# A change to a kernel

A Trainium2 kernel in Tile. Each change is traced through the code before it is run; then its result is given, and at the end why.

## The inputs

From the reference program:

~~~python
D_MODEL = 1024
BATCH = 1
SEQ = 1024
DEPTH = 1
CHUNK = 64
BLOCK_Q = 128
SB_HEADS = 8
SB_HEAD_DIM = 64
SB_WIDTH = SB_HEADS * SB_HEAD_DIM
DIFF_HEADS = 4
DIFF_HEAD_DIM = 64
DIFF_WIDTH = DIFF_HEADS * 2 * DIFF_HEAD_DIM
REL_BUCKETS = 32
REL_MAX_DIST = 128
D_FF = 4 * D_MODEL
N_BRANCHES = 2
IN_COLS = 3 * SB_WIDTH + 3 * DIFF_WIDTH + N_BRANCHES * D_MODEL
NORM_EPS = 1e-6
kernel_name = "hybrid_stickbreak_diffattn_block"
_drawn_inputs = setup_inputs
def setup_inputs(seed: int = 0) -> dict:
    key = jax.random.key(seed)
    ks = jax.random.split(key, 20)
    f32 = jnp.float32
    def w(k, shape, fan_in):
        return jax.random.normal(k, shape, f32) * (fan_in ** -0.5)
    def gain(k, shape):
        return 1.0 + 0.02 * jax.random.normal(k, shape, f32)
    return {
        "x": jax.random.normal(ks[0], (BATCH, SEQ, D_MODEL), f32),
        "w_in": w(ks[1], (DEPTH, D_MODEL, IN_COLS), D_MODEL),
        "w_sb_out": w(ks[2], (DEPTH, SB_WIDTH, D_MODEL), SB_WIDTH),
        "w_diff_out": w(ks[3], (DEPTH, DIFF_WIDTH, D_MODEL), DIFF_WIDTH),
        "w_o": w(ks[4], (DEPTH, D_MODEL, D_MODEL), D_MODEL),
        "lambda_q1": 0.1 * jax.random.normal(ks[5], (DEPTH, DIFF_HEAD_DIM), f32),
        "lambda_k1": 0.1 * jax.random.normal(ks[6], (DEPTH, DIFF_HEAD_DIM), f32),
        "lambda_q2": 0.1 * jax.random.normal(ks[7], (DEPTH, DIFF_HEAD_DIM), f32),
        "lambda_k2": 0.1 * jax.random.normal(ks[8], (DEPTH, DIFF_HEAD_DIM), f32),
        "w_subln": gain(ks[9], (DEPTH, 2 * DIFF_HEAD_DIM)),
        "rel_bias": 0.5 * jax.random.normal(ks[10], (REL_BUCKETS, DIFF_HEADS), f32),
        "g_pre_mix": gain(ks[11], (DEPTH, D_MODEL)),
        "g_post_mix": gain(ks[12], (DEPTH, D_MODEL)),
        "g_pre_mlp": gain(ks[13], (DEPTH, D_MODEL)),
        "g_post_mlp": gain(ks[14], (DEPTH, D_MODEL)),
        "w_up": w(ks[15], (DEPTH, D_MODEL, D_FF), D_MODEL),
        "w_down": w(ks[16], (DEPTH, D_FF, D_MODEL), D_FF),
    }
def setup_inputs(seed=0):
    import zlib
    import numpy as np
    out = dict(_drawn_inputs(seed))
    spreads = {}
    factors = {'lambda_q1': 64.0,
     'w_subln': 4.401,
     'g_post_mix': 10.551,
     'g_pre_mlp': 12.679,
     'g_post_mlp': 18.233}
    for name, (base, spread) in spreads.items():
        noise = np.random.default_rng([zlib.crc32(name.encode()), seed]).standard_normal(out[name].shape)
        drawn = base * np.exp(spread * noise) if base else spread * noise
        out[name] = __import__('jax').numpy.asarray(drawn.astype(out[name].dtype))
    for name, factor in factors.items():
        out[name] = (out[name] * factor).astype(out[name].dtype)
    return out
~~~

## The kernel

This version passes the check below.

~~~python
from contextlib import ExitStack
from functools import partial
import concourse.bass as bass
import concourse.tile as tile
from concourse import mybir
from concourse.masks import make_identity
from concourse._compat import with_exitstack
F32 = mybir.dt.float32
F32R = mybir.dt.float32r
AF = mybir.ActivationFunctionType
ALU = mybir.AluOpType
PSUM = bass.MemoryType.PSUM
DRAM = bass.MemoryType.DRAM
P = 128
S = 1024
D = 1024
NK = D // P
NT = S // P
HALF = 512
N_SB = 4
N_DIFF = 4
DH = 64
SCALE = DH ** -0.5
EPS = 1e-6
ROOT = D ** -0.5
LAM_INIT = 0.2
BIG = 3.0e38
NREL = 1152
DFF = 4096
NF = DFF // P
ORDER = (3, 1, 2, 0)
GATES = [range(0, 2), range(2, 2), range(2, 4), range(4, 4), range(4, 6), range(6, 6), range(6, 8), range(8, 8)]
SBQ, SBK, DFQ, DFK, GATE = 0, 4, 12, 16, 24
@with_exitstack
def hybrid_block_kernel(
    ctx: ExitStack,
    tc: tile.TileContext,
    x: bass.AP,
    w_in: bass.AP,
    w_v: bass.AP,
    w_mix: bass.AP,
    w_o: bass.AP,
    w_up: bass.AP,
    w_down: bass.AP,
    lam4: bass.AP,
    w_subln: bass.AP,
    rel_bias: bass.AP,
    onehot: bass.AP,
    g_cols: bass.AP,
    g_rows: bass.AP,
    out: bass.AP,
):
    nc = tc.nc
    cpool = ctx.enter_context(tc.tile_pool(name="cpool", bufs=1))
    stream = ctx.enter_context(tc.tile_pool(name="stream", bufs=2))
    big = ctx.enter_context(tc.tile_pool(name="big", bufs=16))
    dram = ctx.enter_context(tc.tile_pool(name="dram", bufs=1, space=DRAM))
    ps = ctx.enter_context(tc.tile_pool(name="ps", bufs=1, space=PSUM))
    def acc_tile(name):
        return ps.tile([P, HALF], F32, tag="acc", name=name, bufs=2)
    def tr_tile(name):
        return ps.tile([P, HALF], F32, tag="tr", name=name, bufs=2)
    turn = [0]
    def any_tile(name, tags=("acc", "sc", "av")):
        turn[0] += 1
        return ps.tile([P, HALF], F32, tag=tags[turn[0] % len(tags)], name=name, bufs=2)
    def f32(ap):
        return ap.bitcast(F32)
    def big_tile(name, dt=F32R):
        return big.tile([P, S], dt, tag="big", name=name)
    def big_pair(name):
        return big.tile([P, 2, HALF], F32R, tag="big", name=name)
    def tmp_tile(name):
        return stream.tile([P, HALF], F32, tag="tmp", name=name, bufs=1)
    def load_split(src, name, hi=None, lo=None):
        raw = stream.tile([P, S], F32, tag="raw", name=f"raw_{name}")
        nc.sync.dma_start(out=raw, in_=src)
        if hi is None:
            hi = stream.tile([P, S], F32R, tag="w", name=f"hi_{name}", bufs=4)
            lo = stream.tile([P, S], F32R, tag="w", name=f"lo_{name}", bufs=4)
        nc.scalar.copy(hi, raw)
        nc.vector.tensor_tensor(lo, raw, f32(hi), op=ALU.subtract)
        return hi, lo
    def mean_square(x, junk, accum):
        nc.scalar.activation(junk, x, AF.Square, scale=ROOT, accum_out=accum)
    def rstd_of(ms, pool, name):
        r = pool.tile([P, 1], F32, tag="rstd", name=f"rstd_{name}", bufs=4)
        if len(ms) == 1:
            nc.gpsimd.tensor_scalar(r, ms[0], EPS, 0.0, op0=ALU.add, op1=ALU.add)
        else:
            nc.gpsimd.tensor_scalar(r, ms[0], ms[1], EPS, op0=ALU.add, op1=ALU.add)
        nc.gpsimd.tensor_tensor(r, r, neg_half, op=ALU.pow)
        return r
    ident = cpool.tile([P, P], F32, name="ident")
    make_identity(nc, ident)
    neg_half = cpool.tile([P, 1], F32, name="neg_half")
    nc.gpsimd.memset(neg_half, -0.5)
    ones = cpool.tile([P, P], F32R, name="ones")
    nc.gpsimd.memset(f32(ones), 1.0)
    y_dram = [dram.tile([P, 2, S], F32, name=f"y_dram{u}") for u in range(N_SB + N_DIFF)]
    gate_dram = dram.tile([2 * NK, P, S], F32, name="gate_dram")
    x2_dram = dram.tile([S, D], F32, name="x2_dram")
    h_dram = [[dram.tile([P, 4, HALF], F32, name=f"h_dram{j}{c}") for c in range(2)] for j in range(2)]
    s_dram = {
        name: [dram.tile([P, 2, HALF], F32, name=f"s_dram{name}{i}") for i in range(NF // 4)]
        for name in ("A11", "A12", "A22", "S1", "S2", "S3", "S4")
    }
    bias_dram = dram.tile([N_DIFF, NREL], F32, name="bias_dram")
    bias_rows = dram.tile([N_DIFF, P, NREL], F32, name="bias_rows")
    g_pre_mix = cpool.tile([P, NK], F32, name="g_pre_mix")
    subln = cpool.tile([P, 1], F32, name="subln")
    def load_constants():
        nc.sync.dma_start(out=g_pre_mix, in_=g_cols)
        nc.sync.dma_start(out=subln, in_=w_subln)
        nc.vector.tensor_scalar_mul(subln, subln, 1.0 - LAM_INIT)
    with ExitStack() as actx:
        pa = actx.enter_context(tc.tile_pool(name="pa", bufs=2))
        h_hi = [big_tile(f"h_hi{k}") for k in range(NK)]
        h_lo = [big_tile(f"h_lo{k}") for k in range(NK)]
        def normalised(c):
            xs = []
            for t in range(4 * c, 4 * c + 4):
                if t == 6:
                    last = pa.tile([P, 2, D], F32, tag="v", name="x_67", bufs=3)
                if t < 6:
                    xt = pa.tile([P, D], F32, tag="big_s" if t < 4 else "kh", name=f"x_{t}", bufs=4)
                else:
                    xt = last[:, t - 6, :]
                nc.sync.dma_start(out=xt, in_=x[t * P:(t + 1) * P, :])
                junk = pa.tile([P, D], F32, tag="bias", name=f"junk_{t}", bufs=1)
                ssq = pa.tile([P, 1], F32, tag="ssq", name=f"ssq_{t}", bufs=4)
                mean_square(xt, junk, ssq)
                r = rstd_of([ssq], pa, f"x{t}")
                nc.vector.tensor_scalar_mul(xt, xt, r)
                xs.append(xt)
            return xs
        def transpose_h(c, xs):
            for k in range(NK):
                tr = any_tile(f"trx_{c}_{k}", ("tr", "sc", "av"))
                for j in range(4):
                    nc.tensor.transpose(tr[:, j * P:(j + 1) * P], xs[j][:, k * P:(k + 1) * P], ident)
                cs = slice(c * HALF, (c + 1) * HALF)
                g = g_pre_mix[:, k:k + 1]
                nc.scalar.activation(h_hi[k][:, cs], tr, AF.Copy, scale=g)
                nc.vector.scalar_tensor_tensor(
                    h_lo[k][:, cs], tr, g, f32(h_hi[k][:, cs]), op0=ALU.mult, op1=ALU.subtract
                )
        early = {}
        def project(blk, name, done):
            w_hi, w_lo = early.pop(name, None) or load_split(w_in[blk], name)
            for c in range(2):
                acc = acc_tile(f"acc_{name}_{c}")
                cs = slice(c * HALF, (c + 1) * HALF)
                for k in range(NK):
                    ks = slice(k * P, (k + 1) * P)
                    nc.tensor.matmul(acc, w_hi[:, ks], h_hi[k][:, cs], start=(k == 0), stop=False)
                    nc.tensor.matmul(acc, w_hi[:, ks], h_lo[k][:, cs], start=False, stop=False)
                    nc.tensor.matmul(acc, w_lo[:, ks], h_hi[k][:, cs], start=False, stop=(k == NK - 1))
                done(c, cs, acc)
                yield
        LO, HI = slice(0, DH), slice(DH, P)
        def project_q(blk, name, scale, qs):
            qs += [pa.tile([P, S], F32R, tag="qs", name=f"qs_{name}_{a}", bufs=4) for a in range(2)]
            def done(c, cs, acc):
                for a, (own, other) in enumerate(((LO, HI), (HI, LO))):
                    nc.scalar.activation(qs[a][own, cs], acc[own], AF.Copy, scale=scale)
                    nc.vector.scalar_tensor_tensor(
                        qs[a][other, cs], acc[own], scale, f32(qs[a][own, cs]),
                        op0=ALU.mult, op1=ALU.subtract,
                    )
            yield from project(blk, name, done)
        def project_k(blk, name, kh, kl):
            kh += [pa.tile([P, S], F32R, tag="kh", name=f"kh_{name}_{a}", bufs=4) for a in range(2)]
            kl += [pa.tile([P, S], F32R, tag="kl", name=f"kl_{name}_{a}", bufs=4) for a in range(2)]
            def done(c, cs, acc):
                for a, own in enumerate((LO, HI)):
                    nc.scalar.copy(kh[a][own, cs], acc[own])
                    nc.vector.tensor_tensor(kl[a][own, cs], acc[own], f32(kh[a][own, cs]), op=ALU.subtract)
            yield from project(blk, name, done)
            for a, (own, other) in enumerate(((LO, HI), (HI, LO))):
                nc.sync.dma_start(out=f32(kh[a][other]), in_=f32(kh[a][own]))
                nc.sync.dma_start(out=f32(kl[a][other]), in_=f32(kl[a][own]))
        def project_v(grp, name, diff, vs):
            parts = early.pop(name, None) or [load_split(w_v[2 * grp + i], f"{name}_{i}") for i in range(2)]
            vs += [pa.tile([P, NT, 2 * P], F32R, tag="v", name=f"v_{name}_{u}", bufs=3) for u in range(2)]
            for t in range(NT):
                acc = any_tile(f"acc_{name}_{t}") if name == "sbv0" else acc_tile(f"acc_{name}_{t}")
                ts = slice(t * P, (t + 1) * P)
                for k in range(NK):
                    w_hi, w_lo = parts[k // 4]
                    ks = slice((k % 4) * 256, (k % 4 + 1) * 256)
                    nc.tensor.matmul(acc[:, :256], h_hi[k][:, ts], w_hi[:, ks], start=(k == 0), stop=False)
                    nc.tensor.matmul(acc[:, :256], h_hi[k][:, ts], w_lo[:, ks], start=False, stop=False)
                    nc.tensor.matmul(acc[:, :256], h_lo[k][:, ts], w_hi[:, ks], start=False, stop=(k == NK - 1))
                for u in range(2):
                    src = acc[:, u * P:(u + 1) * P]
                    if diff:
                        hi, lo = vs[u][:, t, 0:P], vs[u][:, t, P:2 * P]
                    else:
                        v4 = vs[u][:, t, :].rearrange("p (a l d) -> p a l d", a=2, l=2)
                        hi, lo = v4[:, :, 0, :], v4[:, :, 1, :]
                        src = src.rearrange("p (a d) -> p a d", a=2)
                    nc.scalar.copy(hi, src)
                    nc.vector.tensor_tensor(lo, src, f32(hi), op=ALU.subtract)
                if t % 2:
                    yield
        def scores(qs, kh, kl, qt, c0, c1, name):
            z = ps.tile([P, HALF], F32, tag="sc", name=name, bufs=2)
            q = qs[:, qt * P:(qt + 1) * P]
            nc.tensor.matmul(z[:, :c1 - c0], q, kh[:, c0:c1], start=True, stop=False)
            nc.tensor.matmul(z[:, :c1 - c0], q, kl[:, c0:c1], start=False, stop=True)
            return z[:, :c1 - c0]
        def score_tile(qt, name):
            if qt < 4:
                return pa.tile([P, HALF], F32, tag="small_s", name=name, bufs=4)
            return pa.tile([P, S], F32, tag="big_s", name=name, bufs=4)
        def chunks(n):
            return [(c, min(c + HALF, n)) for c in range(0, n, HALF)]
        def transposed(w, j, name):
            for g in range(j + 1):
                tr = tr_tile(f"tr_{name}_{g}")
                cols = [(2 * g, 0), (2 * g, 1)]
                cols += [(2 * g + 1, 0), (2 * g + 1, 1)] if g < j else [(2 * g + 1, 1)]
                for i, (kb, qi) in enumerate(cols):
                    nc.tensor.transpose(
                        tr[:, i * P:(i + 1) * P], w[qi][:, kb * P:(kb + 1) * P], ident
                    )
                n = len(cols) * P
                hi = pa.tile([P, HALF], F32R, tag="wt_hi", name=f"wth_{name}_{g}", bufs=2)
                lo = pa.tile([P, HALF], F32R, tag="wt_lo", name=f"wtl_{name}_{g}", bufs=2)
                nc.scalar.copy(hi[:, :n], tr[:, :n])
                nc.vector.tensor_tensor(lo[:, :n], tr[:, :n], f32(hi[:, :n]), op=ALU.subtract)
                yield 2 * g, slice(0, 256), hi[:, 0:256], lo[:, 0:256]
                if g < j:
                    yield 2 * g + 1, slice(0, 256), hi[:, 256:512], lo[:, 256:512]
                else:
                    yield 2 * g + 1, slice(P, 256), hi[:, 256:384], lo[:, 256:384]
        def finish_sb(u, a, j, w, v):
            av = ps.tile([P, HALF], F32, tag="av", name=f"av_{u}_{a}_{j}", bufs=2)
            for kb, qc, hi, lo in transposed(w, j, f"sb{u}_{a}_{j}"):
                st = v[:, kb, a * P:(a + 1) * P]
                nc.tensor.matmul(av[:, qc], st, hi, start=(kb == 0), stop=False)
                nc.tensor.matmul(av[:, qc], st, lo, start=False, stop=(kb == 2 * j + 1))
            part = pa.tile([P, 256], F32, tag="part", name=f"part_{u}_{a}_{j}", bufs=4)[LO]
            nc.scalar.copy(part, av[HI, 0:256])
            nc.vector.tensor_tensor(part, av[LO, 0:256], part, op=ALU.add)
            yt = pa.tile([P, 2, 256], F32R, tag="yt", name=f"yt_{u}_{a}_{j}")
            nc.scalar.copy(yt[LO, 0, :], part)
            nc.vector.tensor_tensor(yt[LO, 1, :], part, f32(yt[LO, 0, :]), op=ALU.subtract)
            nc.sync.dma_start(
                out=y_dram[u][a * DH:(a + 1) * DH, :, j * 256:(j + 1) * 256], in_=f32(yt[LO])
            )
        def steps_sb(u, qs, kh, kl, v):
            for a in range(2):
                for j in ORDER:
                    w = []
                    for qt in (2 * j, 2 * j + 1):
                        nk = (qt + 1) * P
                        name = f"{u}_{a}_{qt}"
                        beta, rest = score_tile(qt, f"beta_{name}"), score_tile(qt, f"rest_{name}")
                        for c0, c1 in chunks(nk):
                            z = scores(qs[a], kh[a], kl[a], qt, c0, c1, f"z_{name}_{c0}")
                            nc.scalar.activation(rest[:, c0:c1], z, AF.Sigmoid, scale=-1.0)
                            last_sigmoid[0] = nc.scalar.activation(beta[:, c0:c1], z, AF.Sigmoid)
                        dg = slice(nk - P, nk)
                        for tl, fill in ((rest, 1.0), (beta, 0.0)):
                            nc.gpsimd.affine_select(
                                tl[:, dg], tl[:, dg], pattern=[[-1, P]], compare_op=ALU.is_gt,
                                fill=fill, base=0, channel_multiplier=1,
                            )
                        back = rest[:, nk - 1::-1]
                        nc.vector.tensor_tensor_scan(back, back, back, 1.0, op0=ALU.mult, op1=ALU.bypass)
                        nc.vector.tensor_tensor(
                            beta[:, :nk - 1], beta[:, :nk - 1], rest[:, 1:nk], op=ALU.mult
                        )
                        w.append(beta)
                    yield 4 * j + 3, partial(finish_sb, u, a, j, w, v)
        def finish_diff(h, j, w, v):
            av = ps.tile([P, HALF], F32, tag="av", name=f"avd_{h}_{j}", bufs=2)[:, 0:256]
            for kb, qc, hi, lo in transposed(w, j, f"df{h}_{j}"):
                nc.tensor.matmul(av[:, qc], v[:, kb, 0:P], hi, start=(kb == 0), stop=False)
                nc.tensor.matmul(av[:, qc], v[:, kb, 0:P], lo, start=False, stop=False)
                nc.tensor.matmul(av[:, qc], v[:, kb, P:2 * P], hi, start=False, stop=(kb == 2 * j + 1))
            yt, sq, r, w = (
                pa.tile([P, 256], F32, tag="part", name=f"{n}_{h}_{j}", bufs=4) for n in ("y", "sq", "r", "w")
            )
            nc.scalar.copy(yt, av)
            nc.scalar.activation(sq, yt, AF.Square)
            both = pa.tile([P, 2, 256], F32R, tag="yt", name=f"sqp_{h}_{j}")
            nc.scalar.copy(both[:, 0, :], sq)
            nc.vector.tensor_tensor(both[:, 1, :], sq, f32(both[:, 0, :]), op=ALU.subtract)
            ss = ps.tile([P, HALF], F32, tag="av", name=f"ss_{h}_{j}", bufs=2)[:, 0:256]
            nc.tensor.matmul(ss, ones, both[:, 0, :], start=True, stop=False)
            nc.tensor.matmul(ss, ones, both[:, 1, :], start=False, stop=True)
            nc.vector.tensor_scalar(sq, ss, 1.0 / P, EPS, op0=ALU.mult, op1=ALU.add)
            nc.scalar.activation(r, sq, AF.Ln)
            nc.scalar.activation(r, r, AF.Exp, scale=-0.5)
            nc.vector.tensor_mul(sq, sq, r)
            nc.vector.scalar_tensor_tensor(w, sq, -0.5, r, op0=ALU.mult, op1=ALU.mult)
            nc.vector.scalar_tensor_tensor(w, w, 1.5, r, op0=ALU.add, op1=ALU.mult)
            nc.vector.scalar_tensor_tensor(yt, yt, subln, w, op0=ALU.mult, op1=ALU.mult)
            both = pa.tile([P, 2, 256], F32R, tag="yt", name=f"yp_{h}_{j}")
            nc.scalar.copy(both[:, 0, :], yt)
            nc.vector.tensor_tensor(both[:, 1, :], yt, f32(both[:, 0, :]), op=ALU.subtract)
            nc.sync.dma_start(out=y_dram[N_SB + h][:, :, j * 256:(j + 1) * 256], in_=f32(both))
        def steps_diff(h, qs, kh, kl, v):
            bias = pa.tile([P, S], F32, tag="bias", name=f"bias_{h}", bufs=1)
            nc.sync.dma_start(
                out=bias, in_=bass.AP(bias_rows.tensor, h * P * NREL + P - 1, [[NREL - 1, P], [1, S]])
            )
            nc.gpsimd.memset(bias[0:DH, S - DH:S], BIG)
            for j in ORDER:
                w = []
                for qt in (2 * j, 2 * j + 1):
                    nk = (qt + 1) * P
                    probs = []
                    sums = pa.tile([P, 2], F32, tag="sums", name=f"sums_{h}_{qt}", bufs=4)
                    for m in range(2):
                        name = f"{h}_{m}_{qt}"
                        s = score_tile(qt, f"s_{name}")
                        low = None
                        for c0, c1 in chunks(nk):
                            z = scores(qs[m], kh[m], kl[m], qt, c0, c1, f"z_{name}_{c0}")
                            prev, low = low, pa.tile([P, 1], F32, tag="low", name=f"low_{name}_{c0}", bufs=6)
                            nc.vector.tensor_tensor_reduce(
                                out=s[:, c0:c1], in0=z, in1=bias[:, S - nk + c0:S - nk + c1],
                                scale=1.0, scalar=BIG if prev is None else prev,
                                op0=ALU.add, op1=ALU.min, accum_out=low,
                            )
                        e = nc.scalar.activation(
                            s[:, :nk], s[:, :nk], AF.Exp, bias=low, scale=-1.0,
                            accum_out=sums[:, m:m + 1],
                        )
                        after_sigmoids(e)
                        probs.append(s)
                    nc.vector.reciprocal(sums, sums)
                    nc.vector.tensor_mul(sums[:, 1:2], sums[:, 1:2], lam)
                    p1, p2 = probs
                    nc.vector.tensor_scalar_mul(p2[:, :nk], p2[:, :nk], sums[:, 1:2])
                    nc.vector.scalar_tensor_tensor(
                        p1[:, :nk], p1[:, :nk], sums[:, 0:1], p2[:, :nk], op0=ALU.mult, op1=ALU.subtract
                    )
                    w.append(p1)
                yield 4 * j + 3, partial(finish_diff, h, j, w, v)
        last_sigmoid = [None]
        def after(ins, first):
            tc.add_manual_dep(
                ins.ins, first.ins.name,
                mybir.DependencyInfo(mybir.DependencyClass.NoSync, mybir.DependencyReason.DATA),
                reason="one activation table at a time",
            )
        tables = []
        def after_sigmoids(ins):
            after(ins, tables[0])
        def setup_bias():
            tbl = pa.tile([32, N_DIFF], F32, tag="tbl", name="tbl", bufs=1)
            nc.sync.dma_start(out=tbl, in_=rel_bias)
            for c in range(3):
                cs = slice(c * 384, (c + 1) * 384)
                oh = pa.tile([32, 384], F32, tag="wt_hi" if c < 2 else "wt_lo", name=f"oh_{c}")
                nc.sync.dma_start(out=oh, in_=onehot[:, cs])
                bp = acc_tile(f"bp_{c}")
                nc.tensor.matmul(bp[:N_DIFF, :384], tbl, oh, start=True, stop=True)
                bvec = pa.tile([N_DIFF, 384], F32, tag="yt", name=f"bvec_{c}")
                nc.vector.tensor_scalar_mul(bvec, bp[:N_DIFF, :384], -1.0)
                nc.sync.dma_start(out=bias_dram[:, cs], in_=bvec)
            for h in range(N_DIFF):
                nc.sync.dma_start(out=bias_rows[h], in_=bias_dram[h:h + 1, :].broadcast_to([P, NREL]))
        def setup_lam():
            l4 = pa.tile([P, 4, DH], F32, tag="big_s", name="l4", bufs=4)
            nc.sync.dma_start(out=l4, in_=lam4.broadcast_to([P, 4, DH]))
            dots = cpool.tile([P, 2], F32, name="dots")
            prod = pa.tile([P, 2, DH], F32, tag="small_s", name="prod", bufs=4)
            nc.vector.tensor_mul(prod, l4[:, 0:2], l4[:, 2:4])
            nc.vector.reduce_sum(dots, prod, axis=mybir.AxisListType.X)
            after_sigmoids(nc.scalar.activation(dots, dots, AF.Exp))
            lam = cpool.tile([P, 1], F32, name="lam")
            nc.vector.tensor_tensor(lam, dots[:, 0:1], dots[:, 1:2], op=ALU.subtract)
            nc.vector.tensor_scalar_add(lam, lam, LAM_INIT)
            return lam
        def gate(b):
            def done(c, cs, acc):
                gt = tmp_tile(f"gt_{b}_{c}")
                nc.any.tensor_copy(gt, acc)
                nc.sync.dma_start(out=gate_dram[b, :, cs], in_=gt)
            yield from project(GATE + b, f"gate{b}", done)
        vs, operands = {}, {}
        def prepare(u):
            h = u % N_SB
            qblk, kblk, scale, name, diff = (
                (SBQ, SBK, SCALE, "sb", False) if u < N_SB else (DFQ, DFK, -SCALE, "df", True)
            )
            qs, kh, kl = [], [], []
            yield from project_q(qblk + h, f"{name}q{h}", scale, qs)
            yield from project_k(kblk + h, f"{name}k{h}", kh, kl)
            if u % 2 == 0:
                pair = []
                yield from project_v(u // 2, f"{name}v{h}", diff, pair)
                vs[u], vs[u + 1] = pair
            operands[u] = (qs, kh, kl, vs[u])
        n_units = N_SB + N_DIFF
        def fill(u, gates):
            if u + 1 < n_units:
                yield from prepare(u + 1)
            for b in gates:
                yield from gate(b)
        xs = normalised(0)
        load_constants()
        early["sbq0"] = load_split(w_in[SBQ], "sbq0")
        transpose_h(0, xs)
        early["sbk0"] = load_split(w_in[SBK], "sbk0")
        qs, kh, kl, pair = [], [], [], []
        parts = [project_q(SBQ, "sbq0", SCALE, qs), project_k(SBK, "sbk0", kh, kl), project_v(0, "sbv0", False, pair)]
        early["sbv0"] = [
            load_split(
                w_v[i], f"sbv0_{i}", *(pa.tile([P, S], F32R, tag=n, name=f"{n}_sbv0_{i}", bufs=4) for n in ("qs", "kl"))
            ) for i in range(2)
        ]
        xs = normalised(1)
        next(parts[0])
        for i in (1, 2, 2):
            next(parts[i])
        transpose_h(1, xs)
        for part in parts:
            for _ in part:
                pass
        operands[0] = (qs, kh, kl, pair[0])
        vs[1] = pair[1]
        setup_bias()
        waiting = None
        for u in range(n_units):
            if u == N_SB:
                tables.append(nc.scalar.preload_act_table_set("natural_log_exp_and_others"))
                after(tables[0], last_sigmoid[0])
                lam = setup_lam()
            filler, done, cost = fill(u, GATES[u]), 0, 0
            size = 2 * len(GATES[u]) + (0 if u + 1 == n_units else 4 if u % 2 == 0 else 8)
            total = 36 * (2 if u < N_SB else 1)
            for weight, finish in (steps_sb(u, *operands[u]) if u < N_SB else steps_diff(u - N_SB, *operands[u])):
                if waiting is not None:
                    waiting()
                waiting = finish
                cost += weight
                while done * total < cost * size:
                    next(filler, None)
                    done += 1
            for _ in filler:
                pass
        waiting()
        for b in range(GATES[-1].stop, 2 * NK):
            for _ in gate(b):
                pass
        def load_gate(b, i):
            g = pa.tile([P, S], F32, tag="big_s", name=f"g_{b}_{i}", bufs=4)
            nc.sync.dma_start(out=g, in_=gate_dram[i * NK + b])
            nc.scalar.activation(g, g, AF.Sigmoid)
            return g
        y = []
        for u in range(N_SB + N_DIFF):
            if u < 6:
                tag = ("qs", "kh", "kl")[u % 3]
                parts = [pa.tile([P, S], F32R, tag=tag, name=f"y{u}_{p}", bufs=4) for p in range(2)]
            else:
                both = pa.tile([P, 2, S], F32R, tag="v", name=f"y{u}", bufs=3)
                parts = [both[:, p, :] for p in range(2)]
            for p in range(2):
                nc.sync.dma_start(out=f32(parts[p]), in_=y_dram[u][:, p, :])
            y.append(parts)
        m_hi = [[None] * (NK // 2), [None] * (NK // 2)]
        m_lo = [[None] * (NK // 2), [None] * (NK // 2)]
        for b in range(NK):
            w_hi, w_lo = load_split(w_mix[b], f"mix{b}")
            g = [load_gate(b, i) for i in range(2)]
            accs = [[any_tile(f"mix{b}_{i}_{c}") for c in range(2)] for i in range(2)]
            for k in range(NK):
                i, ks = k // 4, slice(k * P, (k + 1) * P)
                y_hi, y_lo = y[k]
                for st, mv, first, last in ((w_hi, y_hi, True, False), (w_hi, y_lo, False, False), (w_lo, y_hi, False, True)):
                    for c in range(2):
                        cs = slice(c * HALF, (c + 1) * HALF)
                        nc.tensor.matmul(
                            accs[i][c], st[:, ks], mv[:, cs],
                            start=(first and k % 4 == 0), stop=(last and k % 4 == 3),
                        )
            for c in range(2):
                cs = slice(c * HALF, (c + 1) * HALF)
                if b % 2 == 0:
                    m_hi[c][b // 2] = big_pair(f"m_hi{c}_{b}")
                    m_lo[c][b // 2] = big_pair(f"m_lo{c}_{b}")
                hi, lo = m_hi[c][b // 2][:, b % 2, :], m_lo[c][b // 2][:, b % 2, :]
                for i in range(2):
                    nc.vector.tensor_mul(g[i][:, cs], accs[i][c], g[i][:, cs])
                m = g[0][:, cs]
                nc.vector.tensor_add(m, m, g[1][:, cs])
                nc.scalar.copy(hi, m)
                nc.vector.tensor_tensor(lo, m, f32(hi), op=ALU.subtract)
    pb = ctx.enter_context(tc.tile_pool(name="pb", bufs=2))
    def page(name, shape=None, dt=F32R):
        return pb.tile(shape or [P, S], dt, tag="page", name=name, bufs=24)
    def pair_page(name, dt=F32R):
        return page(name, [P, 2, HALF], dt)
    def wide(name, dt=F32):
        return stream.tile([P, 2, HALF], dt, tag="w", name=name, bufs=4)
    def tmp_tile(name):
        return pb.tile([P, HALF], F32, tag="tmp", name=name, bufs=2)
    def row(name, shape=None):
        return pb.tile(shape or [P, S], F32, tag="row", name=name, bufs=4)
    def raw_tile(name, shape=None):
        return stream.tile(shape or [P, S], F32, tag="raw", name=f"raw_{name}")
    def split(hi, lo, raw):
        nc.scalar.copy(hi, raw)
        nc.vector.tensor_tensor(lo, raw, f32(hi), op=ALU.subtract)
    def bank(tag, name):
        return ps.tile([P, HALF], F32, tag=tag, name=name, bufs=2)
    BANKS = ("acc", "sc", "av", "tr")
    wo = []
    for k in range(NK):
        parts = (page(f"wo_hi{k}"), page(f"wo_lo{k}")) if k > 1 else ()
        wo.append(load_split(w_o[k * P:(k + 1) * P, :], f"wo{k}", *parts))
    def load_row(i, tile_):
        nc.sync.dma_start(out=tile_, in_=g_rows[i:i + 1, :].broadcast_to([P, D]))
        return tile_
    g_post, g_pre = (load_row(i, page(f"grow{i}", [P, D], F32)) for i in range(2))
    hb = {}
    def h_pages(name, make):
        hb[name] = [(make(f"h{name}{q}_hi"), make(f"h{name}{q}_lo")) for q in range(2)]
    def split_h(name, q, raw):
        split(*hb[name][q], raw)
    def h_block(j, c, q):
        return h_dram[j][c][:, 2 * q:2 * q + 2, :]
    def finish_tile(t):
        c, tt = t // 4, t % 4
        ts = slice(tt * P, (tt + 1) * P)
        accs = [any_tile(f"o_{t}_{n}") for n in range(2)]
        for k in range(NK):
            hi, lo = wo[k]
            mh, ml = m_hi[c][k // 2][:, k % 2, ts], m_lo[c][k // 2][:, k % 2, ts]
            for st, mv, first, last in ((mh, hi, True, False), (mh, lo, False, False), (ml, hi, False, True)):
                for n in range(2):
                    nc.tensor.matmul(
                        accs[n], st, mv[:, n * HALF:(n + 1) * HALF],
                        start=(first and k == 0), stop=(last and k == NK - 1),
                    )
        if t == NT - 1:
            load_h()
        xt, o = row(f"xr_{t}"), row(f"or_{t}")
        nc.sync.dma_start(out=xt, in_=x[t * P:(t + 1) * P, :])
        s2 = pb.tile([P, 2], F32, tag="ssq", name=f"s2_{t}", bufs=4)
        for n in range(2):
            mean_square(accs[n], o[:, n * HALF:(n + 1) * HALF], s2[:, n:n + 1])
        r = rstd_of([s2[:, 0:1], s2[:, 1:2]], pb, f"o{t}")
        for n in range(2):
            ns = slice(n * HALF, (n + 1) * HALF)
            nc.vector.tensor_mul(o[:, ns], accs[n], g_post[:, ns])
        nc.vector.scalar_tensor_tensor(xt, o, r, xt, op0=ALU.mult, op1=ALU.add)
        ssq = pb.tile([P, 1], F32, tag="ssq1", name=f"sx_{t}", bufs=4)
        mean_square(xt, o, ssq)
        nc.scalar.dma_start(out=x2_dram[t * P:(t + 1) * P, :], in_=xt)
        r = rstd_of([ssq], pb, f"x2{t}")
        nc.vector.scalar_tensor_tensor(o, xt, r, g_pre, op0=ALU.mult, op1=ALU.mult)
        for j in range(2):
            tr = tr_tile(f"trh_{t}_{j}")
            for i in range(4):
                k = 4 * j + i
                nc.tensor.transpose(tr[:, i * P:(i + 1) * P], o[:, k * P:(k + 1) * P], ident)
            if t == NT - 1:
                for q in range(2):
                    nc.scalar.copy(hraw[j, 1, q][:, :, LATE], tr[:, q * 256:(q + 1) * 256].rearrange("p (k t) -> p k t", k=2))
                continue
            ht = tmp_tile(f"ht_{t}_{j}")
            nc.scalar.copy(ht, tr)
            nc.scalar.dma_start(out=h_dram[j][c][:, :, ts], in_=ht.rearrange("p (k t) -> p k t", k=4))
    UP = NF // 2
    AHEAD = 4
    def raw_up(f, name):
        raw = raw_tile(name)
        nc.sync.dma_start(out=raw, in_=w_up[f])
        return raw
    def split_f0(n, raw):
        hi, lo = page(f"wa_hi{n}"), page(f"wa_lo{n}")
        split(hi, lo, raw)
        return hi, lo
    EARLY, LATE = slice(0, HALF - P), slice(HALF - P, HALF)
    hraw = {}
    def load_h():
        for q in range(2):
            for j, c in ((0, 1), (0, 0), (1, 1), (1, 0)):
                make = wide if q == 0 else pair_f32 if c else row_pair
                hraw[j, c, q] = make(f"hraw{j}{c}{q}")
                cs = EARLY if c else slice(0, HALF)
                nc.sync.dma_start(out=hraw[j, c, q][:, :, cs], in_=h_block(j, c, q)[:, :, cs])
    def pair_f32(name):
        return pair_page(name, F32)
    def row_pair(name):
        return row(name, [P, 2, HALF])
    def sums(n, s1):
        f0, f1 = (raw_up(2 * n + i, f"up{n}_{i}") for i in range(2))
        wa = None if n < AHEAD else split_f0(n, f0)
        a11, a12, a21, a22 = (f[:, i * HALF:(i + 1) * HALF] for f in (f0, f1) for i in range(2))
        nc.gpsimd.tensor_tensor(s1, a21, a22, op=ALU.add)
        nc.gpsimd.tensor_tensor(a21, a11, a21, op=ALU.subtract)
        nc.gpsimd.tensor_tensor(a11, s1, a11, op=ALU.subtract)
        nc.gpsimd.tensor_tensor(a12, a12, a11, op=ALU.subtract)
        return n, wa, s1, f0, f1
    def split_sums(n, wa, s1, f0, f1):
        w1 = pair_page(f"w1_{n}")
        split(w1[:, 0, :], w1[:, 1, :], s1)
        w24 = page(f"w24_hi{n}"), page(f"w24_lo{n}")
        split(*w24, f0)
        w32 = page(f"w32_hi{n}"), page(f"w32_lo{n}")
        split(*w32, f1)
        return wa, (w1[:, 0, :], w1[:, 1, :]), w24, w32
    first_a = []
    for t in range(NT):
        finish_tile(t)
        if t == 0:
            for n in range(AHEAD):
                first_a.append(split_f0(n, raw_up(2 * n, f"ahead{n}")))
        if t == 3:
            for name, j in (("B11", 0), ("B21", 1)):
                h_pages(name, big_pair)
                for q in range(2):
                    raw = raw_tile(f"h{name}{q}", [P, 2, HALF])
                    nc.sync.dma_start(out=raw, in_=h_block(j, 0, q))
                    split_h(name, q, raw)
        if t == 4:
            sums0 = sums(0, stream.tile([P, HALF], F32, tag="tmp", name="s1_0", bufs=1))
    def product(acc, a, b, first=True):
        a_hi, a_lo = a
        for k in range(4):
            ks = slice(k * P, (k + 1) * P)
            h_hi, h_lo = (x[:, k % 2, :] for x in hb[b][k // 2])
            for i, (st, mv) in enumerate(((a_hi, h_hi), (a_hi, h_lo), (a_lo, h_hi))):
                nc.tensor.matmul(
                    acc, st[:, ks], mv, start=(first and k == 0 and i == 0), stop=(k == 3 and i == 2),
                    skip_group_check=True,
                )
    def relu2(dst, src):
        nc.scalar.activation(dst, src, AF.Relu)
        nc.scalar.activation(dst, dst, AF.Square)
    def blocks(pages, i):
        return tuple(x[:, i * HALF:(i + 1) * HALF] for x in pages)
    state = []
    p1s = [pair_page(f"p1_{i}", F32) for i in range(AHEAD // 2)]
    u11s = [pair_page(f"u11_{i}", F32) for i in range(AHEAD // 2)]
    for i in range(AHEAD // 2):
        accs = [bank("acc", f"c11_{2 * i + e}") for e in range(2)]
        for e in range(2):
            product(accs[e], blocks(first_a[2 * i + e], 0), "B11")
            nc.scalar.copy(p1s[i][:, e, :], accs[e])
        for e in range(2):
            product(accs[e], blocks(first_a[2 * i + e], 1), "B21", first=False)
            relu2(u11s[i][:, e, :], accs[e])
            state.append((p1s[i][:, e, :], u11s[i][:, e, :]))
    weights0 = split_sums(*sums0)
    for name, make in (("B22", big_pair), ("T2", big_pair), ("T1", pair_page), ("T3", pair_page), ("T4", pair_page)):
        h_pages(name, make)
    for cs in (EARLY, LATE):
        def split_part(name, q, raw):
            hi, lo = hb[name][q]
            split(hi[:, :, cs], lo[:, :, cs], raw)
        hs = [[hraw[j, c, q][:, :, cs] for j, c in ((0, 1), (0, 0), (1, 1), (1, 0))] for q in range(2)]
        for q, (b12, b11, b22, b21) in enumerate(hs):
            nc.vector.tensor_tensor(b11, b12, b11, op=ALU.subtract)
            split_part("B22", q, b22)
            nc.vector.tensor_tensor(b12, b22, b12, op=ALU.subtract)
            nc.vector.tensor_tensor(b22, b22, b11, op=ALU.subtract)
            split_part("T2", q, b22)
        for q, (b12, b11, b22, b21) in enumerate(hs):
            split_part("T1", q, b11)
        for q, (b12, b11, b22, b21) in enumerate(hs):
            split_part("T3", q, b12)
        for q, (b12, b11, b22, b21) in enumerate(hs):
            nc.vector.tensor_tensor(b21, b21, b22, op=ALU.subtract)
            split_part("T4", q, b21)
    STORED = ("A11", "S1", "S2", "A22", "S3", "S4", "A12")
    def up_pair(n):
        ahead = n < AHEAD
        wa, w1, w24, w32 = weights0 if n == 0 else split_sums(*sums(n, row(f"s1_{n}", [P, HALF])))
        u1, u2 = wide(f"u1_{n}"), wide(f"u2_{n}")
        u12, u21, u22 = u1[:, 1, :], u2[:, 0, :], u2[:, 1, :]
        v, q = tmp_tile(f"v_{n}"), tmp_tile(f"q_{n}")
        b, c, d = (bank(tag, f"p_{tag}{n}") for tag in BANKS[1:])
        if ahead:
            p1, u11 = state[n]
            e, f = (bank("acc", f"p{i}_{n}") for i in (3, 4))
            product(b, blocks(w24, 0), "T2")
            nc.vector.tensor_tensor(v, b, p1, op=ALU.add)
            product(c, w1, "T1")
            nc.vector.tensor_tensor(u12, c, v, op=ALU.add)
            product(e, blocks(w24, 1), "B22")
            nc.vector.tensor_tensor(u12, e, u12, op=ALU.add)
            relu2(u12, u12)
            product(d, blocks(w32, 0), "T3")
            nc.vector.tensor_tensor(q, d, v, op=ALU.add)
            nc.vector.tensor_tensor(u22, c, q, op=ALU.add)
            relu2(u22, u22)
            product(f, blocks(w32, 1), "T4")
            nc.vector.tensor_tensor(u21, f, q, op=ALU.add)
            relu2(u21, u21)
        else:
            u11 = u1[:, 0, :]
            a = bank("acc", f"c11_{n}")
            product(a, blocks(wa, 0), "B11")
            p1 = tmp1(f"p1_{n}")
            nc.scalar.copy(p1, a)
            product(b, blocks(w24, 0), "T2")
            nc.vector.tensor_tensor(v, b, p1, op=ALU.add)
            product(d, blocks(w32, 0), "T3")
            nc.vector.tensor_tensor(q, d, v, op=ALU.add)
            product(c, w1, "T1")
            nc.vector.tensor_tensor(u22, c, q, op=ALU.add)
            relu2(u22, u22)
            product(a, blocks(wa, 1), "B21", first=False)
            relu2(u11, a)
            product(c, blocks(w24, 1), "B22", first=False)
            nc.vector.tensor_tensor(u12, c, v, op=ALU.add)
            relu2(u12, u12)
            product(d, blocks(w32, 1), "T4", first=False)
            nc.vector.tensor_tensor(u21, d, v, op=ALU.add)
            relu2(u21, u21)
        parts = {"A11": u11, "A12": u21, "A22": u22}
        us12, us34 = wide(f"us12_{n}"), wide(f"us34_{n}")
        s1, s2, s3, s4 = us12[:, 0, :], us12[:, 1, :], us34[:, 0, :], us34[:, 1, :]
        nc.gpsimd.tensor_tensor(s1, u12, u22, op=ALU.add)
        nc.gpsimd.tensor_tensor(s2, s1, u11, op=ALU.subtract)
        nc.gpsimd.tensor_tensor(s3, u11, u12, op=ALU.subtract)
        nc.gpsimd.tensor_tensor(s4, u21, s2, op=ALU.subtract)
        parts |= {"S1": s1, "S2": s2, "S3": s3, "S4": s4}
        for name, part in parts.items():
            queue = nc.sync if name[0] == "S" else nc.scalar
            queue.dma_start(out=s_dram[name][n // 2][:, n % 2, :], in_=part)
    def tmp1(name):
        return stream.tile([P, HALF], F32, tag="tmp", name=name, bufs=1)
    for n in range(UP):
        up_pair(n)
    PP = UP // 2
    BY_TILE = 4
    wd = w_down.rearrange("(pp e j p) (k d) -> j k pp p e d", e=2, j=2, p=P, k=2)
    lower, upper, p5s, chain = [], [], [], []
    def load_a(name, pp):
        raw = raw_tile(f"{name}_{pp}", [P, 2, HALF])
        nc.sync.dma_start(out=raw, in_=s_dram[name][pp])
        return raw
    def load_b(j, k, pp, name):
        raw = row(f"b{j}{k}_{name}_{pp}", [P, 2, HALF])
        nc.sync.dma_start(out=raw, in_=wd[j, k, pp])
        return raw
    def parts_of(raw, name, pp):
        hi, lo = pair_page(f"{name}_hi{pp}"), pair_page(f"{name}_lo{pp}")
        split(hi, lo, raw)
        return hi, lo
    def sub(out, in0, in1):
        nc.gpsimd.tensor_tensor(out, in0, in1, op=ALU.subtract)
    def big_f32(name):
        return big.tile([P, 2, HALF], F32, tag="big", name=name)
    def right(name, pp):
        if name == "B11":
            b11, b12 = load_b(0, 0, pp, "a"), load_b(0, 1, pp, "a")
            t1 = wide(f"t1_{pp}") if pp < 4 else big_f32(f"t1_{pp}")
            sub(t1, b12, b11)
            chain.append(t1)
            return b11
        if name == "T1":
            return chain[pp]
        if name == "T2":
            sub(chain[pp], load_b(1, 1, pp, "b"), chain[pp])
            return chain[pp]
        if name == "T4":
            b21 = load_b(1, 0, pp, "c")
            sub(b21, chain[pp], b21)
            return b21
        if name == "T3":
            b22, b12 = load_b(1, 1, pp, "d"), load_b(0, 1, pp, "d")
            sub(b12, b22, b12)
            return b12
        if name == "B22":
            return load_b(1, 1, pp, "e")
        return load_b(1, 0, pp, "f")
    def accumulate(acc, factors, t, first, last):
        (a_hi, a_lo), (b_hi, b_lo) = factors
        ts = slice(t * P, (t + 1) * P)
        for e in range(2):
            for i, (st, mv) in enumerate(((a_hi, b_hi), (a_hi, b_lo), (a_lo, b_hi))):
                nc.tensor.matmul(
                    acc, st[:, e, ts], mv[:, e, :], start=(first and e == 0 and i == 0), stop=(last and e == 1 and i == 2)
                )
    g_post2 = load_row(2, big_f32("grow2").rearrange("p a b -> p (a b)"))
    pending = {}
    def begin_rows(t, tot):
        xt, o = big_f32(f"xf_{t}"), big_f32(f"of_{t}")
        nc.sync.dma_start(out=xt.rearrange("p a b -> p (a b)"), in_=x2_dram[t * P:(t + 1) * P, :])
        s2 = pb.tile([P, 2], F32, tag="ssq", name=f"sf2_{t}", bufs=4)
        pending[t] = tot, xt, o, s2
    def half_rows(t, n):
        tot, xt, o, s2 = pending[t]
        mean_square(tot[:, n, :], o[:, n, :], s2[:, n:n + 1])
        nc.vector.tensor_tensor(tot[:, n, :], tot[:, n, :], g_post2[:, n * HALF:(n + 1) * HALF], op=ALU.mult)
    def end_rows(t):
        tot, xt, o, s2 = pending[t]
        r = rstd_of([s2[:, 0:1], s2[:, 1:2]], pb, f"f{t}")
        for n in range(2):
            nc.vector.scalar_tensor_tensor(o[:, n, :], tot[:, n, :], r, xt[:, n, :], op0=ALU.mult, op1=ALU.add)
            nc.sync.dma_start(out=out[t * P:(t + 1) * P, n * HALF:(n + 1) * HALF], in_=o[:, n, :])
    def evict(left, t, acc):
        if left == "A11":
            lower.append(big_f32(f"lower{t}"))
            nc.scalar.copy(lower[t][:, 0, :], acc)
        elif left == "S1":
            if t % 2 == 0:
                p5s.append(big_f32(f"p5_{t}"))
            nc.scalar.copy(p5s[t // 2][:, t % 2, :], acc)
        elif left == "S2":
            nc.vector.tensor_tensor(lower[t][:, 1, :], acc, lower[t][:, 0, :], op=ALU.add)
        elif left == "A22":
            upper.append(big_f32(f"upper{t}"))
            nc.scalar.copy(upper[t][:, 0, :], acc)
        elif left == "S3":
            v, q, p4, p5 = lower[t][:, 1, :], upper[t][:, 1, :], upper[t][:, 0, :], p5s[t // 2][:, t % 2, :]
            nc.vector.tensor_tensor(q, acc, v, op=ALU.add)
            nc.gpsimd.tensor_tensor(p4, q, p4, op=ALU.subtract)
            nc.gpsimd.tensor_tensor(q, q, p5, op=ALU.add)
            nc.gpsimd.tensor_tensor(v, v, p5, op=ALU.add)
            begin_rows(4 + t, upper[t])
            for n in range(2):
                half_rows(4 + t, n)
            end_rows(4 + t)
        elif left == "S4":
            nc.vector.tensor_tensor(lower[t][:, 1, :], acc, lower[t][:, 1, :], op=ALU.add)
            begin_rows(t, lower[t])
            half_rows(t, 1)
        else:
            nc.vector.tensor_tensor(lower[t][:, 0, :], acc, lower[t][:, 0, :], op=ALU.add)
            half_rows(t, 0)
            end_rows(t)
    for left, other in zip(STORED, ("B11", "T1", "T2", "T4", "T3", "B22", "B21")):
        accs = [bank(BANKS[t], f"d{left}_{t}") for t in range(4)]
        together = PP - BY_TILE if left == "A12" else PP
        kept = []
        for pp in range(PP):
            factors = parts_of(load_a(left, pp), f"l{left}", pp), parts_of(right(other, pp), f"r{other}", pp)
            if pp >= together:
                kept.append(factors)
                continue
            for t in range(4):
                accumulate(accs[t], factors, t, pp == 0, pp == PP - 1)
        for t in range(4):
            for i, factors in enumerate(kept):
                accumulate(accs[t], factors, t, False, i == len(kept) - 1)
            evict(left, t, accs[t])
def _layout(inputs):
    import numpy as np
    a = {k: np.asarray(v) for k, v in inputs.items()}
    w_in = a["w_in"][0].reshape(NK, P, 40, P)
    vcols = np.concatenate([a["w_in"][0][:, 1024:1536], a["w_in"][0][:, 2560:3072]], axis=1)
    rel = np.arange(NREL) - (S - 1)
    starts = np.array([1, 2, 3, 4, 5, 6, 7, 8, 12, 16, 23, 32, 46, 64, 91])
    bucket = np.searchsorted(starts, np.abs(rel), side="right") + np.where(rel > 0, 16, 0)
    onehot = (np.arange(32)[:, None] == bucket[None, :]).astype(np.float32)
    mix = np.concatenate([a["w_sb_out"][0], a["w_diff_out"][0]], axis=0)
    return {
        "x": a["x"][0],
        "w_in": w_in.transpose(2, 1, 0, 3).reshape(40, P, D),
        "w_v": vcols.reshape(2, 4, P, 4, 256).transpose(3, 0, 2, 1, 4).reshape(8, P, 1024),
        "w_mix": mix.reshape(NK, P, NK, P).transpose(2, 1, 0, 3).reshape(NK, P, D),
        "w_o": a["w_o"][0],
        "w_up": a["w_up"][0].reshape(NK, P, NF, P).transpose(2, 1, 0, 3).reshape(NF, P, D),
        "w_down": a["w_down"][0],
        "lam4": np.stack([a["lambda_q1"][0], a["lambda_q2"][0], a["lambda_k1"][0], a["lambda_k2"][0]])[None],
        "w_subln": a["w_subln"][0].reshape(P, 1),
        "rel_bias": a["rel_bias"],
        "onehot": onehot,
        "g_cols": a["g_pre_mix"][0].reshape(NK, P).T,
        "g_rows": np.stack([a["g_post_mix"][0], a["g_pre_mlp"][0], a["g_post_mlp"][0]]),
    }
def kernel(**inputs):
    import numpy as np
    import concourse.bacc as bacc
    from concourse.bass_utils import run_bass_kernel_spmd
    nc = bacc.Bacc("TRN2", target_bir_lowering=False, num_devices=1)
    arrays, args = {}, []
    for name, a in _layout(inputs).items():
        a = np.ascontiguousarray(a)
        arrays[f"in_{name}_dram"] = a
        args.append(
            nc.dram_tensor(f"in_{name}_dram", a.shape, mybir.dt.from_np(a.dtype), kind="ExternalInput").ap()
        )
    args.append(nc.dram_tensor("out_dram", (S, D), F32, kind="ExternalOutput").ap())
    with tile.TileContext(nc, schedule_with_timeline_sim=True) as tc:
        hybrid_block_kernel(tc, *args)
    r = run_bass_kernel_spmd(nc, [arrays], core_ids=[0])
    return r.results[0]["out_dram"].reshape(1, S, D)
~~~

## The check

Each version is built for the chip and then run in the instruction-level simulator with its race detector on. The run must end, and the outputs must be finite and agree with the reference within bounds. A version can fail by a data race, a semaphore race, a deadlock, NaN or inf, wrong values, a read of memory that it has not written, or a refusal by the build. The simulator fills memory that was never written with NaN and refuses most reads of bytes that still belong to an earlier tile. Tile gives a tile its slot at its first write; tiles of one tag take their slots in the order in which the code first writes them, while other ready work may be reordered; a deadlock over slots is found when the kernel is built.

## Change 1, to the kernel above

~~~diff
--- before.py
+++ after.py
@@ -732,8 +732,6 @@
             queue.dma_start(out=s_dram[name][n // 2][:, n % 2, :], in_=part)
     def tmp1(name):
         return stream.tile([P, HALF], F32, tag="tmp", name=name, bufs=1)
-    for n in range(UP):
-        up_pair(n)
     PP = UP // 2
     BY_TILE = 4
     wd = w_down.rearrange("(pp e j p) (k d) -> j k pp p e d", e=2, j=2, p=P, k=2)
@@ -785,6 +783,10 @@
                 nc.tensor.matmul(
                     acc, st[:, e, ts], mv[:, e, :], start=(first and e == 0 and i == 0), stop=(last and e == 1 and i == 2)
                 )
+    for n in range(UP - 1):
+        up_pair(n)
+    first_b = [right("B11", pp) for pp in range(2)]
+    up_pair(UP - 1)
     g_post2 = load_row(2, big_f32("grow2").rearrange("p a b -> p (a b)"))
     pending = {}
     def begin_rows(t, tot):
@@ -838,7 +840,7 @@
         together = PP - BY_TILE if left == "A12" else PP
         kept = []
         for pp in range(PP):
-            factors = parts_of(load_a(left, pp), f"l{left}", pp), parts_of(right(other, pp), f"r{other}", pp)
+            factors = parts_of(load_a(left, pp), f"l{left}", pp), parts_of(first_b[pp] if left == "A11" and pp < 2 else right(other, pp), f"r{other}", pp)
             if pp >= together:
                 kept.append(factors)
                 continue
~~~

### Trace

1. The diff, hunk by hunk.
   - Hunk 1 removes `for n in range(UP): up_pair(n)` from its place after `tmp1`.
   - Hunk 2 puts, after `accumulate`, the loop `for n in range(UP - 1)`, then `first_b = [right("B11", pp) for pp in range(2)]`, then `up_pair(UP - 1)`. With UP = 16 the last pair is n = 15. Tags touched: `row` (pool `pb`, bufs=4) and `w` (pool `stream`, bufs=4), plus the list `chain`.
   - Hunk 3 makes left = "A11" with pp 0 and 1 use `first_b[pp]` in place of a fresh `right` call.

2. Are the names bound? `wd`, `load_b`, `sub`, `big_f32`, `chain` and `right` are all defined above the new lines, and `tmp1` above them too. Closed.

3. Is `chain` still in step? `first_b` appends entries 0 and 1. In the A11 pass pp = 0, 1 skip `right`, and pp = 2..7 append entries 2..7. `return chain[pp]` then finds the right tile, and `b11` for pp 0 and 1 is returned through `first_b`. The early loads read only `w_down`, an input. Values and DRAM sources close.

4. Tag `row`, four slots. First writes run: s1_14, b00_a_0, b01_a_0, b00_a_1, b01_a_1, s1_15. Can s1_15 get a slot? s1_14 frees after `split(w1[:, 0, :], w1[:, 1, :], s1)`. `sub(t1, b12, b11)` is the last access of each b12, so both b01 slots free once the subs have run. The two b11 tiles stay until the split in `parts_of` of the A11 pass. From a pool of free slots s1_15 takes a b12 slot. Only a strict rotation would tie it to b00_a_0, and the printed lines do not show one. This tag closes, provided the two subs run.

5. Tag `w`, four slots. Do the subs get theirs? `t1 = wide(f"t1_{pp}") if pp < 4` gives t1_0 and t1_1 this tag. up_pair(14) wrote u1_14, u2_14, us12_14 and us34_14; these free after the gpsimd sums and the DMAs into `s_dram`, none of which needs anything later. t1_0 and t1_1 are then written, before u1_15 in code order. Slots held: 2.

6. up_pair(15) on the same tag: 15 < AHEAD is false, so `u11 = u1[:, 0, :]`. u1_15 is first written by `relu2(u22, u22)`'s sibling writes; correction: u2_15 gets its first write by `nc.vector.tensor_tensor(u22, c, q, op=ALU.add)`, and u1_15 by `relu2(u11, a)`. Either way both are written before the sums. Slots held: 4.

7. Next is `nc.gpsimd.tensor_tensor(s1, u12, u22, op=ALU.add)`. It is the first write of us12_15, so it needs a fifth slot. Could u1_15 or u2_15 be freed first? This instruction reads u12 in u1_15 and u22 in u2_15, so neither can be released before it has run. Three tiles of the pair must be live at once, and two slots remain.

8. Could t1_0 or t1_1 be freed first? `chain[0]` is read by the split under left = "S1" (T1), rewritten and read by the split under "S2" (T2), and read by `sub(b21, chain[pp], b21)` under "A22". Its release needs all of these. The T2 split writes page rT2_hi0, which in tag `page` comes after lS1_hi7.

9. lS1_hi7 is the split of `load_a("S1", 7)`, which reads `s_dram["S1"][7]`. Half 1 of that tile is stored by the DMA of s1 in up_pair(15), and s1 is written by the very instruction of step 7. The same chain holds for t1_1 through rT2_hi1. Reordering of ready work does not help: the T2 split is not ready before its page, and tiles of one tag keep their order of first writes. The cycle is closed: us12_15 waits for t1_0 or t1_1, whose release waits for the S1 load, which waits for us12_15.

10. In the version before the change, t1_0..t1_3 came after us34_15, so up_pair(15) had four slots and the cycle was absent.

11. Remaining places: the new operands keep their engines. `sub` on gpsimd touches SBUF only, which suits the Trainium skill's PSUM page rule that GpSimd has no PSUM access. PSUM banks and accumulation flags in the down products are unchanged. No pool or tag grows, so no space sum is needed.

12. Weighed: step 4 closes with slots freed by the subs; steps 7 to 9 give a slot cycle on tag `w` in every schedule, met at the first write of us12_15. Such a cycle shows when the kernel is built, before any value is computed. The forecast is a deadlock.

Verdict before the run: it deadlocks (chance of passing: 3 in 100).

### Result

The version deadlocked.

~~~text
DeadlockException: Deadlock detected!
Tile b00_a_4_11463 (needed by I-11464, InstDMACopy from kernel.py::745) is waiting for a slot of tag 'row' of pool 'pb' (bufs=4); all of that tag's slots are held by b00_a_2_11383, b00_a_3_11423, b01_a_2_11385, b01_a_3_11425.
Tile us12_15_11290 (needed by I-11292, InstTensorTensor from kernel.py::725) is waiting for a slot of tag 'w' of pool 'stream' (bufs=4); all of that tag's slots are held by t1_0_11151, t1_1_11157, u1_15_11183, u2_15_11184.
Tile raw_A11_7_11577 (needed by I-11578, InstDMACopy from kernel.py::741) is waiting for a slot of tag 'raw' of pool 'stream' (bufs=2); all of that tag's slots are held by raw_A11_5_11497, raw_A11_6_11537.
If the tiles on a line above must be live at the same time, raise bufs= for their tag or give some of them another tag.
  line 891, in kernel: with tile.TileContext(nc, schedule_with_timeline_sim=True) as tc:
~~~

## Trying a fix

Steps 7 to 9 found this: the message's second line is their cycle, us12_15 waiting on tag 'w' while t1_0, t1_1, u1_15 and u2_15 hold its four slots. The early t1_0 and t1_1 need another tag; 'page' has room, while 'big' is full of B11, B21, B22 and T2.

~~~diff
--- before.py
+++ after.py
@@ -756,5 +756,5 @@
         if name == "B11":
             b11, b12 = load_b(0, 0, pp, "a"), load_b(0, 1, pp, "a")
-            t1 = wide(f"t1_{pp}") if pp < 4 else big_f32(f"t1_{pp}")
+            t1 = pair_page(f"t1_{pp}", F32) if pp < 2 else wide(f"t1_{pp}") if pp < 4 else big_f32(f"t1_{pp}")
             sub(t1, b12, b11)
             chain.append(t1)
~~~

Tag 'w' again has four slots for up_pair(15); t1_2 and t1_3 follow us34_15. Tag 'page' holds 12 tiles of T1, T3 and T4, 7 weights of one pair and the 2 new tiles: 21 of 24. The down passes need 4 pages per pp, and both tiles are free before A12 keeps 16. Tag 'row' closes once the subs free both b01 slots. The slot size is unchanged, so no space is added. Passing is likely. Chance of passing: 91 in 100.

The patched version passed the check.

The run confirms that the slot cycle on tag `w` is gone and that tag `page` holds t1_0 and t1_1 without a new one; the patched version was not run on a chip. It cures the fault for the check and keeps the whole prefetch. It gives up two of the 24 `page` slots until the "T4" uses under "A22". More slots for tag `w` might also do, with space to be counted; no run tested that.

## Why change 1 failed

The rule comes from the stated slot order: a tag's tiles take slots in order of first write, and a tile written early keeps its slot until its last use. Before the change, every `t1` tile in tag `w` was first written after us34_15, so the four tiles of up_pair(15) had the tag's four slots to themselves.

On a chip. The build stops while the instructions are being ordered, so no program exists and nothing reaches a chip.

The trace in hindsight. Steps 5 to 9 decided it, and they hold. Recounted: 2 + 2 = 4 slots; pair 15 stores into index 15 // 2 = 7, half 1, as step 9 has it. Step 4 left strict rotation open; u2_15 is among the holders, and its first write comes after the split that reads s1_15, so s1_15 had found its `row` slot. The patched version leaves that tag as it was and passed. The trace did not follow the consequences in tags `row` and `raw`, which the message adds.

To carry over. When a helper call is hoisted as a prefetch, list every tile it first-writes, not only the one it returns. For each tag, add those whose release waits on the block it now precedes to the slots that block needs live together; the sum must not exceed the tag's `bufs`.
